# A change to a kernel

A Trainium2 kernel in Tile. Each change is traced through the code before it is run; then its result is given, and at the end why.

## The inputs

From the reference program:

~~~python
D_MODEL = 1024
BATCH = 1
SEQ = 512
DEPTH = 1
CHUNK = 64
D_MIX = D_MODEL
D_MLSTM = D_MIX // 2
N_MLSTM_HEADS = 4
DH_MLSTM = D_MLSTM // N_MLSTM_HEADS
CONV_W = 4
D_GMLP = D_MIX - D_MLSTM
N_GMLP_GROUPS = 8
DG_GMLP = D_GMLP // N_GMLP_GROUPS
GMLP_BLOCK = 128
D_IN = 4 * D_MLSTM + 2 * N_MLSTM_HEADS + 2 * D_GMLP
N_EXPERT_GROUPS = 4
EXPERTS_PER_GROUP = 8
N_EXPERTS = N_EXPERT_GROUPS * EXPERTS_PER_GROUP
TOP_K = 2
D_FF_EXPERT = 512
MOE_BLOCK = 128
EPS = 1e-6
DEPTH_2 = 2
N_MIXERS = 2
N_HGRN_LAYERS = (DEPTH_2 + 1) // 2
N_ATTN_LAYERS = DEPTH_2 // 2
HGRN_EXPAND = 128
HGRN_HEADS = D_MODEL // HGRN_EXPAND
HGRN_KEY_DIM = HGRN_EXPAND
HGRN_VAL_DIM = D_MODEL // HGRN_HEADS
HGRN_QK_WIDTH = HGRN_HEADS * HGRN_KEY_DIM
HGRN_V_WIDTH = HGRN_HEADS * HGRN_VAL_DIM
HGRN_IN_WIDTH = 2 * HGRN_QK_WIDTH + 2 * HGRN_V_WIDTH
HGRN_CHUNK = 64
ATTN_HEAD_DIM = 128
DILATED_GROUPS = ((128, 1), (512, 4), (2048, 16))
HEADS_PER_GROUP = 4
N_GROUPS = len(DILATED_GROUPS)
def setup_inputs(seed=0):
    out = dict(first_inputs(seed))
    for name, value in second_inputs(seed + 1).items():
        if name != "x":
            out[name + "_2"] = value
    return out
def setup_inputs(seed=0):
    import zlib
    import numpy as np
    out = dict(_drawn_inputs(seed))
    spreads = {}
    factors = {'b_igate': 64.0,
     'g_gmlp_v': 128.384,
     'b_spatial': 200.0,
     'b_router_group': 3.001,
     'b_router_expert': 3.042,
     'norm_mix_2': 3.174,
     'norm_ffn_2': 3.084,
     'hgrn_lb_logits_2': 2.816,
     'hgrn_out_norm_2': 4.092,
     'final_norm_2': 7.119}
    for name, (base, spread) in spreads.items():
        noise = np.random.default_rng([zlib.crc32(name.encode()), seed]).standard_normal(out[name].shape)
        drawn = base * np.exp(spread * noise) if base else spread * noise
        out[name] = __import__('jax').numpy.asarray(drawn.astype(out[name].dtype))
    for name, factor in factors.items():
        out[name] = (out[name] * factor).astype(out[name].dtype)
    return out
~~~

## The kernel

This version passes the check below. Parts that the changes do not touch are left out, as marked.

~~~python
from contextlib import ExitStack
import math
import numpy as np
import concourse.bass as bass
import concourse.tile as tile
from concourse import mybir
import concourse._compat as _compat
def _warn_once_fixed(msg, *args, **kwargs):
    pass
_compat.warn_once_per_call_stack = _warn_once_fixed
_compat.log.warn_once_per_call_stack = _warn_once_fixed
FT = mybir.dt.float32
# ... lines 13 to 19 left out
PSUM = bass.MemoryType.PSUM
# ... lines 21 to 24 left out
class Kern:
    def __init__(s, tc, a):
        s.tc, s.nc, s.a = tc, tc.nc, a
        s.slot = 0
    def after(s, later, earlier):
        s.tc.add_manual_dep(later.ins, earlier.ins.name,
                            mybir.DependencyInfo(mybir.DependencyClass.NoSync, mybir.DependencyReason.DATA),
                            reason="issue order")
    def rsqrt(s, ss, scale, n, out=None, pool=None):
# ... lines 34 to 43 left out
        for _ in range(3):
# ... lines 45 to 51 left out
    def evac_split(s, H, L, src, g=None, eng=None, then=None):
        eng = eng or s.nc.vector
        if g is None:
            return s.nc.scalar.copy(H, src), eng.tensor_sub(L, src, H.bitcast(FT))
        else:
            r = s.nc.scalar.activation(H, src, AF.Copy, scale=g)
            if then:
                s.after(r, then)
            if eng is s.nc.vector:
                eng.scalar_tensor_tensor(L, src, g, H.bitcast(FT), op0=OP.mult, op1=OP.subtract)
            else:
                s.nc.scalar.activation(src, src, AF.Copy, scale=g)
                eng.tensor_sub(L, src, H.bitcast(FT))
    def wload(s, src, parts=None, w=None):
        if w is not None:
            s.nc.sync.dma_start(w, src)
# ... lines 68 to 70 left out
        if tag is None:
            w = []
            for i, nm in enumerate(("wH", "wL")):
                t = s.whl.tile([128, 1024], FR, name=nm)
                t = t.bitcast(FT)
                w.append(t)
# ... lines 77 to 79 left out
            w = pool.tile([128, 2048], FT, name="raw", tag=tag, bufs=1)
            to = [w[:, 0:1024], w[:, 1024:2048]]
        if parts is not None:
            for i in range(2):
                parts[i].append((to[i], src[:, i * 1024:(i + 1) * 1024]))
        elif tag is None:
            for i in range(2):
                s.nc.sync.dma_start(to[i], src[:, i * 1024:(i + 1) * 1024])
        else:
            s.nc.sync.dma_start(w, src)
        return w
    def wgain(s, src):
        pool, tag = s.slots[s.slot % len(s.slots)]
        s.slot += 1
        w = pool.tile([128, 2048], FT, name="raw", tag=tag, bufs=1)
        return s.row_bcast(w[:, 0:1024], src, 1024)
# ... lines 96 to 99 left out
    def wsplit(s, w, u, g=None, eng=None, then=None):
        with s.tc.high_priority(offset=s.ahead):
            H = s.whl.tile([128, 1024], FR, name="wH", bufs=s.wbufs)
# ... lines 103 to 114 left out
    def transpose_rows(s, h, i, x, halves=(0, 4), turns=None):
        nc = s.nc
        for k in halves:
            ps = s.ps.tile([128, 4, 128], FT, name="aux")
            for kk in range(4):
                t = nc.tensor.transpose(ps[:, kk, :], h[:, i, (k + kk) * 128:(k + kk + 1) * 128], s.ident)
                if turns is not None:
                    turns.append(t)
# ... lines 123 to 125 left out
    def row_scales(s, h, rc, i, c=None, then=None, halves=False):
# ... lines 127 to 135 left out
        else:
            r = nc.scalar.activation(sq, h[:, i], AF.Square, accum_out=ss)
            if then:
                s.after(r, then)
        s.rsqrt(ss, 1.0 / 1024, 1, out=rc[:, c:c + 1])
        return r
    def finish(s, h, pool, gain, out):
# ... lines 143 to 146 left out
            r = s.small.tile([128, 1], FT, name="r1")
# ... lines 148 to 151 left out
        def store(i, o, r, then=None):
            c, rows = split[i], slice(i * 128, (i + 1) * 128)
            if c:
                t = nc.scalar.activation(o[:, :c], o[:, :c], AF.Copy, scale=r)
                if then:
                    s.after(t, then)
# ... lines 158 to 163 left out
        o2, r2, _ = scale(2)
# ... lines 165 to 167 left out
    def spread(s, rc, pool, then=None):
        ps = s.ps.tile([128, 4, 128], FT, name="aux")
        for i in range(4):
            t = s.nc.tensor.transpose(ps[:, i], rc[:, i:i + 1].to_broadcast([128, 128]), s.ident)
            if then:
                s.after(t, then)
        rb = pool.tile([128, 512], FT, name="rb")
        s.nc.scalar.copy(rb, ps.rearrange("p a b -> p (a b)"))
        return rb
    def norm_x(s, h):
        x = s.split_x()
        rc = s.small.tile([128, 4], FT, name="rc", bufs=2)
        with s.tc.high_priority(offset=400):
            for i in range(4):
                s.transpose_rows(h, i, x)
# ... lines 183 to 191 stand in the diff
        out = []
        for _ in range(4):
            o = s.pm.tile([128, 512], FT, name="mm")
            out.append(o)
        aH, aL = act
        n = len(units) * 2
        W = dict(pre or {})
        def split(ui):
            if ui not in W:
                w, u = units[ui]
                W[ui] = s.wsplit(w, u, None if g is None else g[:, 2 * ui:2 * ui + 2])
            return W[ui]
        seen = [0] * 4
        s.mms = []
        for k, j in order or [(k, j) for k in range(n) for j in range(4)]:
# ... lines 207 to 217 left out
            for p, (l, r) in enumerate(ops):
                s.mms.append(nc.tensor.matmul(out[j], l, r, start=(seen[j] == 0 and p == 0),
# ... lines 220 to 222 left out
    def add_h(s, h, i, n, o, rc=None):
        hs = h[:, i, n * 512:(n + 1) * 512]
        with s.tc.high_priority(offset=s.evac):
# ... lines 226 to 229 left out
    def out_rows(s, h, w, act, k0=0, rc=None):
# ... lines 231 to 233 left out
        for i in range(4):
            js = slice(i * 128, (i + 1) * 128)
            for n in range(2):
                o = s.pm.tile([128, 512], FT, name="mm")
# ... lines 238 to 243 left out
    def out_tiles(s, h, ws, act, rc=None):
        W = [[s.wsplit(w, u) for u in range(2)] for w in ws]
        aH, aL = act
        for i in range(4):
            js = slice(i * 128, (i + 1) * 128)
            for n in range(2):
                o = s.pm.tile([128, 512], FT, name="mm")
                for k in range(4):
                    H, L = W[n][k // 2]
                    c = slice(k % 2 * 512, k % 2 * 512 + 512)
                    for p, (l, r) in enumerate(((aH, H), (aH, L), (aL, H))):
                        s.nc.tensor.matmul(o, l[:, k, js], r[:, c], start=(k == 0 and p == 0), stop=(k == 3 and p == 2))
                s.add_h(h, i, n, o, rc)
    def out_half(s, h, n, w, act, ks, rc=None, tiles=False):
        order = [(k, i) for i in range(4) for k in range(4)] if tiles else None
        o = s.dense(unit_list([w]), act, True, ks=ks, order=order)
# ... lines 260 to 266 stand in the diff
        return s.row_bcast(t, src, n)
def mixer(s, h, later):
    nc, a, tc = s.nc, s.a, s.tc
    v = nc.vector
    cst = s.mx
    x = s.split_x()
    parts = [[], []]
    Wv = [s.wload(a["w_in"][0], parts)]
    def rows(i):
        nc.sync.dma_start(h[:, i], a["x"][i * 128:(i + 1) * 128])
    rows(0)
    for i, p in enumerate(parts):
        nc.sync.dma_start(*p[0])
    for i in range(1, 4):
        rows(i)
    Wv.append(s.wload(a["w_in"][1]))
    zero = s.wk.tile([128, 512], BF, name="zero", tag="row")
    v.memset(zero, 0.0)
    def idle(n, then=None):
        pz = s.ps.tile([128, 512], FT, name="aux")
        for i in range(n):
            t = nc.tensor.matmul(pz, zero[:, 0:128], zero, start=True, stop=True)
            if then:
                s.after(t, then)
        return t
    g1 = s.col(cst, a["norm1_g"], 8, "g1")
    rc = s.small.tile([128, 4], FT, name="rc", bufs=2)
    s.turned = idle(9)
    turns, copied, pre = [], [], {}
    for i in range(4):
        copied.append(s.transpose_rows(h, i, x, turns=turns)[0])
        if not i:
            for r in turns:
                s.after(r, s.turned)
            idle(4, turns[-1])
# ... lines 302 to 320 stand in the diff
                            channel_multiplier=-1)
    va = cst.tile([128, 4, 4, 130], FT, name="va")
    v.memset(va[:, :, :, 128:130], 1.0)
    first = [(k + kk, i) for k in (0, 4) for i in range(4) for kk in range(4)]
    o = s.dense(unit_list(Wv), x, True, g=g1, order=first, pre=pre)
    for i in range(1, 4):
        for r in turns[8 * i:8 * i + 8]:
            s.after(r, s.mms[12 * i - 7])
    for i in range(4):
        nc.scalar.activation(va[:, i, :, 0:128], o[i].rearrange("p (h d) -> p h d", h=4), AF.Copy, scale=rc[:, i:i + 1])
    rb = s.spread(rc, cst)
    qk = cst.tile([128, 8, 512], FT, name="qk")
    xp = s.wk.tile([128, 2, 515], FT, name="xpad", tag="big", bufs=2)
    v.memset(xp[:, :, 0:3], 0.0)
    for c in range(2):
        o = s.dense(unit_list([s.wload(a["w_in"][2 * c + 2 + i]) for i in range(2)]), x, False, g=g1)
        for j in range(4):
# ... lines 338 to 341 left out
            v.tensor_scalar(acc, xq[:, 3:515], cv[:, f, 3:4], None, op0=OP.mult)
            for i in range(3):
                v.scalar_tensor_tensor(acc, xq[:, i:i + 512], cv[:, f, i:i + 1], acc, op0=OP.mult, op1=OP.add)
            nc.scalar.activation(qk[:, f], acc, AF.Silu)
    later()
    wH = s.whl.tile([128, 8, 128], FR, name="wH")
    wL = s.whl.tile([128, 8, 128], FR, name="wL")
    for k in range(8):
        s.evac_split(wH[:, k], wL[:, k], wif[:, k], g1[:, k:k + 1])
    gp = s.pm.tile([128, 512], FT, name="mm")
# ... lines 352 to 356 left out
    for b, dst in ((0, ir), (1, lf)):
        v.tensor_mul(dst, gp[32 * b:32 * b + 4], rb[32 * b:32 * b + 4])
        v.tensor_scalar(dst, dst, bif[0:4, b:b + 1], None, op0=OP.add)
# ... lines 360 to 363 left out
    ab = s.wk.tile([4, 512], FT, name="row")
    v.tensor_scalar(ab, lf, 0.0, None, op0=OP.min)
    t = s.wk.tile([4, 512], FT, name="row")
    v.scalar_tensor_tensor(t, ab, 2.0, lf, op0=OP.mult, op1=OP.subtract)
    nc.scalar.activation(t, t, AF.Exp)
    nc.scalar.activation(t, t, AF.Ln, bias=1.0)
    v.tensor_sub(lf, ab, t)
    M = cst.tile([4, 512], FT, name="M")
    v.tensor_tensor_scan(M, lf, ir, 0.0, op0=OP.add, op1=OP.max)
    ones = s.wk.tile([4, 512], FT, name="row")
    v.memset(ones, 1.0)
    rowA, colB = [], cst.tile([128, 4, 4], FT, name="colB")
    pc = s.ps.tile([128, 8, 4], FT, name="aux")
    for J in range(4):
        n = 512 - 128 * J
        r = s.wk.tile([4, 512], FT, name="rowA", tag="row")[:, :n]
        v.tensor_tensor_scan(r, ones[:, :n], lf[:, 128 * J:], 0.0, op0=OP.mult, op1=OP.add)
        cb = s.wk.tile([4, 128], FT, name="cb")
        v.tensor_sub(cb, ir[:, 128 * J:128 * J + 128], r[:, 0:128])
        v.tensor_sub(r, r, M[:, 128 * J:])
# ... lines 384 to 391 stand in the diff
    nc.scalar.activation(eM, pc[:, 4:8], AF.Exp, scale=-1.0)
    z = so.rearrange("p i (h d) -> p i h d", h=4)
    nq = cst.tile([128, 4, 4], FT, name="nq")
    for hd in range(4):
        PT = []
        for J in range(4):
            n = 512 - 128 * J
            S = s.ps.tile([128, 512], FT, name="aux")
            nc.tensor.matmul(S[:, :n], qk[:, 4 + hd, 128 * J:128 * J + 128], qk[:, hd, 128 * J:], start=True, stop=True)
            R = s.ps.tile([128, 512], FT, name="aux")
            nc.tensor.matmul(R[:, :n], sel[:, hd], rowA[J], start=True, stop=True)
            E = s.wk.tile([128, 512], FT, name="t2")
            nc.scalar.activation(E[:, :n], R[:, :n], AF.Exp, bias=colB[:, J, hd:hd + 1])
            nc.gpsimd.affine_select(E[:, 0:128], E[:, 0:128], pattern=[[1, 128]], compare_op=OP.is_ge, fill=0.0,
                                    base=0, channel_multiplier=-1)
            pt = s.wk.tile([128, n], FT, name=f"pt{J}")
            v.scalar_tensor_tensor(pt, S[:, :n], 128.0 ** -0.5, E[:, :n], op0=OP.mult, op1=OP.mult)
            PT.append(pt)
        for I0 in (0, 2):
            N = s.ps.tile([128, 2, 130], FT, name="aux")
            for I in (I0, I0 + 1):
                for J in range(I + 1):
                    nc.tensor.matmul(N[:, I - I0], PT[J][:, (I - J) * 128:(I - J + 1) * 128], va[:, J, hd],
                                     start=(J == 0), stop=(J == I))
# ... lines 416 to 425 left out
    for i in range(4):
        v.scalar_tensor_tensor(vg[:, i], vg[:, i], vr[:, i:i + 1], gv, op0=OP.mult, op1=OP.mult)
# ... lines 428 to 448 left out
    def y_T(src, k0):
        for e in range(4):
            ps = s.ps.tile([128, 512], FT, name="aux")
            for i in range(4):
                nc.tensor.transpose(ps[:, i * 128:(i + 1) * 128], src[:, i, e * 128:(e + 1) * 128], s.ident)
            s.evac_split(yT[0][:, k0 + e], yT[1][:, k0 + e], ps, gy[:, k0 + e:k0 + e + 1])
# ... lines 455 to 459 left out
    for g in range(8):
        gs = slice(g * 64, (g + 1) * 64)
        mx = s.ps.tile([128, 4, 64], FT, name="aux")
        nc.tensor.matmul(mx, wsp[:, g], vg[:, :, gs], start=True, stop=True)
        v.scalar_tensor_tensor(u[:, :, gs], mx, bs[:, g:g + 1], u[:, :, gs], op0=OP.add, op1=OP.mult)
# ... lines 465 to 476 left out
def pack_mixer(I):
# ... lines 478 to 484 left out
    wif = np.zeros((128, 8, 128), np.float32)
    wif[:, :, 0:4] = w[:, 2048:2052].reshape(8, 128, 4).transpose(1, 0, 2)
    wif[:, :, 32:36] = w[:, 2052:2056].reshape(8, 128, 4).transpose(1, 0, 2)
    d["w_if"] = wif
    d["b_if"] = c(np.stack([I["b_igate"][0], I["b_fgate"][0]], 1))
    d["conv"] = c(I["conv_qk"][0].reshape(4, 8, 128).transpose(2, 1, 0))
    d["g_y"] = c(np.concatenate([I["g_mlstm_out"][0], I["g_gmlp_out"][0]]).reshape(8, 128).T)
    d["g_gmlp_v"] = I["g_gmlp_v"][0]
    d["norm1_g"] = c(I["norm1_g"][0].reshape(8, 128).T)
    d["b_sp"] = c(I["b_spatial"][0].T)
    d["w_sp"] = c(I["w_spatial"][0].transpose(2, 0, 1))
    wo = I["w_out"][0].reshape(2, 4, 128, 2, 512).transpose(0, 3, 2, 1, 4)
    d["w_out"] = c(wo.reshape(4, 128, 2048))
    e = np.zeros((36, 4, 128), np.float32)
    for i in range(4):
        e[i, i] = e[32 + i, i] = 1
# ... lines 501 to 518 stand in the diff
    nc.gpsimd.tensor_copy(order[:, 0], tab[:, 2])
    nc.gpsimd.tensor_scalar(starts, tab[:, 0, 0:32], 1.0 / 128, None, op0=OP.mult)
    for k in range(8):
        v.tensor_scalar(wr[:, k], wr[:, k], g2[:, k:k + 1], None, op0=OP.mult)
    nc.gpsimd.memset(s.sd, 0.0)
    nc.gpsimd.tensor_copy(s.sd[:, :, 1], tab[:, 1, 0:4])
    nc.gpsimd.tensor_scalar(s.sd[:, :, 5], tab[:, 1, 0:4], -1024.0, None, op0=OP.add)
    return g2, wr, brt, tab, io, order, starts
def moe(s, h, tables, early):
    nc, a, tc = s.nc, s.a, s.tc
    v = nc.vector
    mo, wk, late, sd = s.mo, s.wk, s.late, s.sd
    g2, wr, brt, tab, io, order, starts = tables
    row = tab[:, 0]
    eid, movable, twice = row[:, 32:64], tab[:, 1, 32:64], tab[:, 1, 64:96]
    strict, ones = order[:, 0], order[:, 1]
# ... lines 535 to 538 left out
        return (late if other else s.rt).tile([128, 8, 128], FT, name="xg", bufs=1)
    first = [s.pm.tile([128, 4, 128], FT, name="gu", bufs=2) for _ in range(2)]
    rc = s.small.tile([128, 4], FT, name="rc", bufs=2)
    def columns(i):
        xt = features(i == 3)
        if i == 3:
            s.row_scales(h, rc, i)
        pt = []
        for k in (0, 4):
            ps = s.ps.tile([128, 4, 128], FT, name="aux")
            for kk in range(4):
                pt.append(nc.tensor.transpose(ps[:, kk, :], h[:, i, (k + kk) * 128:(k + kk + 1) * 128], s.ident))
            if k and i == 3:
                v.tensor_copy(xt[:, 4:8], ps)
            else:
                nc.scalar.copy(xt[:, k:k + 4], ps)
# ... lines 555 to 561 stand in the diff
    def in_order(*groups):
        for g, n in zip(groups, groups[1:]):
            for m in n:
                s.after(m, g[-1])
    lg, pen, l1 = T("lg", 4, 36), T("pen", 4, 4), T("l1", 4, 32)
    A = T("A", 4, 32, dt=BF)
    E = T("E", 2, 4, 32)
    gm, m1, m2, sm = T("gm", 4), T("m1", 4), T("m2", 4), T("sm", 3, 4)
    gl = lg[:, :, 0:4]
    def choose(i, pl):
        c = slice(i, i + 1)
        def maximum(x, powers, m, e, f):
            v.tensor_reduce(m[:, c], x, axis=AX.X, op=OP.max)
            v.scalar_tensor_tensor(e, x, m[:, c], powers, op0=OP.is_equal, op1=OP.mult, accum_out=sm[:, f, c])
        def first(out, e, f, op):
            v.tensor_scalar(out, e, 2.0, sm[:, f, c], op0=OP.mult, op1=op)
        l, p = l1[:, i], pen[:, i]
        v.scalar_tensor_tensor(lg[:, i], pl, rc[:, c], brt, op0=OP.mult, op1=OP.add)
        maximum(gl[:, i], row[:, 96:100], gm, p, 0)
        first(p, p, 0, OP.is_le)
        v.scalar_tensor_tensor(l.rearrange("p (g e) -> p g e", g=4), p[:, :, None].to_broadcast([128, 4, 8]), -1e30,
                               lg[:, i, 4:36].rearrange("p (g e) -> p g e", g=4), op0=OP.mult, op1=OP.add)
        for r, m in enumerate((m1, m2)):
            e = E[:, r, i]
            maximum(l, row[:, 64:96], m, e, 1 + r)
            first(e, e, 1 + r, OP.is_gt)
            if r == 0:
                v.scalar_tensor_tensor(l, e, -2e30, l, op0=OP.mult, op1=OP.add)
        return v.tensor_add(A[:, i], E[:, 0, i], E[:, 1, i])
    eg, pg, d, q = T("eg", 4, 4), T("pg", 4), T("d", 4), T("q", 4)
    def weigh(then, ranked):
        s.after(v.tensor_tensor(eg, gl, gm[:, :, None].to_broadcast([128, 4, 4]), op=OP.subtract), then)
        s.after(nc.scalar.activation(eg, eg, AF.Exp), ranked)
        s.after(v.tensor_sub(d, m2, m1), then)
        s.after(nc.scalar.activation(d, d, AF.Exp), ranked)
        s.after(nc.scalar.copy(sd[:, :, 0], rc), ranked)
        def rest(then):
            first = wk.tile([128, 4, 32], FT, name="first", tag="pq", bufs=1)
            v.tensor_tensor(first, E[:, 0], eid[:, None, :].to_broadcast([128, 4, 32]), op=OP.mult)
            v.tensor_reduce(sd[:, :, 2], first, axis=AX.X, op=OP.add)
            s.after(v.tensor_reduce(pg, eg, axis=AX.X, op=OP.add), then)
# ... lines 603 to 608 left out
    slot, sq = T("slot", 2, 4), T("sq", 5, 2, 4)
# ... lines 610 to 613 left out
        return wk.tile([128, 4, 128], FT, name="oh", bufs=2)
    oh = onehots()
    def place(i):
        p = s.pm.tile([128, 2, 32], FT, name="dn", bufs=4)
        for j in range(i + 1):
            t = nc.tensor.matmul(p[:, 0], strict if j == i else ones, A[:, j], start=(j == 0), stop=(j == i))
            s.after(t, s.turned)
        if i == 3:
            for j in range(4):
                nc.tensor.matmul(p[:, 1], ones, A[:, j], start=(j == 0), stop=(j == 3))
        c = nc.scalar.copy(rank[:, i], p[:, 0])
        if i == 3:
            c = nc.scalar.copy(rank[:, 4], p[:, 1])
        for e in range(2):
            r = v.scalar_tensor_tensor(oh[:, i, 64 * e:64 * e + 64], io[:, 0:64], rank[:, i, e:e + 1],
                                       A[:, i, e:e + 1].to_broadcast([128, 64]), op0=OP.is_equal, op1=OP.mult)
        return r, c
    def side_of(oh, then=None):
        ps = s.pm.tile([128, 16], FT, name="dn", bufs=4)
        for i in range(4):
            s.turned = nc.tensor.matmul(ps, oh[:, i], sd[:, i], start=(i == 0), stop=(i == 3))
            if then:
                s.after(s.turned, then)
        k = wk.tile([128, 16], FT, name="kept", bufs=3)
        nc.scalar.copy(k, ps)
# ... lines 639 to 647 left out
    def in_pair(p):
        return at_slots(sq[:, p // 4], io[:, 128 * (p % 4):128 * (p % 4) + 128], 128)
    def prepare(p, oh, then):
        side = side_of(oh, then)
        at = wk.tile([128, 1], I32, name="at", bufs=2)
        v.tensor_scalar(at, side[:, 5:6], 1024.0, None, op0=OP.add)
        nc.gpsimd.indirect_dma_start(xs[p % 2], None, s.rows, bass.IndirectOffsetOnAxis(ap=at, axis=0),
                                     bounds_check=511, oob_is_err=False)
        return side
    def pick(i):
        for k in range(8):
            t = nc.tensor.matmul(first[k // 4][:, k % 4], h[:, i, k * 128:(k + 1) * 128], oh[:, i],
                                 start=(i == 0 and k % 4 == 0), stop=(i == 3), skip_group_check=True)
            s.after(t, s.turned)
        s.turned = t
    out = s.mms
    pls, pt, mm = [], [], []
    for i in range(4):
        nc.gpsimd.dma_start(s.rows[i * 128:(i + 1) * 128], h[:, i])
        xt, t = columns(i)
        pt.append(t)
        p, t = logits(i, xt)
        pls.append(p)
        mm.append(t)
# ... lines 672 to 682 stand in the diff
        key, e0, hit, fl = T("key", 32), T("e0", 1), T("hit", 32), T("fl", 1)
        r = v.scalar_tensor_tensor(key, cn, float(CAP), eid, op0=OP.is_gt, op1=OP.mult)
        s.after(r, last)
        v.tensor_reduce(e0, key, axis=AX.X, op=OP.max)
        v.scalar_tensor_tensor(hit, eid, e0, movable, op0=OP.is_equal, op1=OP.mult, accum_out=fl)
        mv, by = T("mv", 32), T("by", 1)
        v.tensor_scalar(by, e0, -1.0, float(TWICE), op0=OP.mult, op1=OP.add)
        v.scalar_tensor_tensor(mv, twice, fl, hit, op0=OP.mult, op1=OP.subtract)
        v.tensor_scalar(mv, mv, by, -1.0, op0=OP.mult, op1=OP.mult)
        v.tensor_add(mv, eid, mv)
        nb, oe, ob = T("nb", 32), T("oe", 32), T("ob", 32)
        past = wk.tile([128, 32, 512 // CAP - 1], FT, name="past", tag="pq", bufs=1)
        v.tensor_tensor(past, cn[:, :, None].to_broadcast([128, 32, 512 // CAP - 1]),
                        row[:, None, 1:512 // CAP].to_broadcast([128, 32, 512 // CAP - 1]), op=OP.is_gt)
        v.tensor_reduce(nb, past, axis=AX.X, op=OP.add)
        v.tensor_sub(nb, nb, hit)
        v.tensor_tensor_scan(oe, io[:, 1:2].to_broadcast([128, 32]), nb, 0.0, op0=OP.mult, op1=OP.add)
# ... lines 700 to 716 left out
        q = wk.tile([128, 2, 4, 32], FT, name="pq", tag="pq", bufs=1)
# ... lines 718 to 720 left out
        last = v.tensor_tensor(sq, f[:, None].to_broadcast([128, 5, 2, 4]),
                               tab[:, 1, 100:105, None, None].to_broadcast([128, 5, 2, 4]), op=OP.subtract)
        s.after(v.tensor_scalar(slot, f, -float(NE * CAP), None, op0=OP.add), last)
        ei = T("ei", NB + 1 + NE, p=1, dt=I32)
        r = v.tensor_copy(ei[:, NB + 1:], mv[0:1])
        s.after(r, last)
        s.after(v.tensor_copy(ei[:, NB:NB + 1], oe[0:1, 31:32]), last)
# ... lines 728 to 730 left out
        s.after(v.tensor_copy(pairs[0:64], m2_[0:64, :, 0]), last)
        s.after(v.tensor_copy(pairs[64:128], m2_[64:128, :, 1]), last)
        def blocks(then):
# ... lines 734 to 736 left out
            s.after(v.tensor_tensor(b1, ob[:, None, :].to_broadcast([128, NB, 32]), bb, op=OP.is_le), then)
            s.after(v.tensor_tensor(b2, oe[:, None, :].to_broadcast([128, NB, 32]), bb, op=OP.is_gt), then)
# ... lines 739 to 751 left out
    def turn(x, side, e, odd, between):
        xg = features(odd)
        for k in (0, 4):
            ps = s.ps.tile([128, 4, 128], FT, name="aux")
            then = s.turned
            for kk in range(4):
                s.turned = nc.tensor.transpose(ps[:, kk], x[:, (k + kk) * 128:(k + kk + 1) * 128], s.ident)
                s.after(s.turned, then)
# ... lines 760 to 764 left out
    def prepare_over(oh, then=None):
        side = side_of(oh, then)
        at = wk.tile([128, 1], I32, name="at", bufs=2)
        v.scalar_tensor_tensor(at, side[:, 5:6], 2.0, tab[:, 1, 110:111], op0=OP.mult, op1=OP.add)
        x = wk.tile([128, 512], FT, name="xo", tag="pq", bufs=1)
        nc.gpsimd.memset(x, 0.0)
        nc.gpsimd.indirect_dma_start(x, None, s.rows.rearrange("t (b n) -> (t b) n", b=2),
                                     bass.IndirectOffsetOnAxis(ap=at, axis=0), bounds_check=1023, oob_is_err=False)
        return x, side
    def over_slots(sl):
        return at_slots(sl, io[:, 0:CAP], CAP)
    def turn_over(x, side, e):
        xg = features(False)
        ps = s.ps.tile([128, 4, 128], FT, name="aux")
        then = s.turned
        for k in range(4):
            s.turned = nc.tensor.transpose(ps[:, k], x[:, k * 128:(k + 1) * 128], s.ident)
            s.after(s.turned, then)
# ... lines 783 to 785 left out
    def hidden(pg_, pu, ax, m, between=None):
# ... lines 787 to 790 left out
        pt = s.ps.tile([128, 4, 128], FT, name="aux")
        for f in range(4):
            s.turned = nc.tensor.transpose(pt[:, f, :m], sg[:m, f * 128:(f + 1) * 128], s.ident[:m, :m])
            if last:
                s.after(s.turned, last)
        hT = late.tile([128, 4, 128], FT, name="hT", bufs=1)
        nc.scalar.copy(hT[:, :, :m], pt[:, :, :m])
        ot = late.tile([128, 512], FR, name="ot", bufs=2)
        v.tensor_scalar(ot[:m], io[:m], ax[:m, 1:2], None, op0=OP.is_equal)
# ... lines 800 to 805 left out
    def scatter(n, y, ot, m, then=None, add_then=None):
        for i in range(4):
            pc = s.pm.tile([128, 512], FT, name="dn", bufs=4)
            for k, r in enumerate(y):
                t = nc.tensor.matmul(pc, ot[:m, i * 128:(i + 1) * 128], r[:m], start=(k == 0), stop=(k == 1))
                if then:
                    s.after(t, then)
            s.add_h(h, i, n, pc)
            if add_then:
                s.after(s.added, add_then)
# ... lines 816 to 823 left out
    def gate_up():
        return [s.pm.tile([128, 512], FT, name="gu", bufs=2) for _ in range(2)]
    def mlp(cur, W, extra, then, midway):
# ... lines 827 to 830 left out
        for w in range(2):
            for k in range(8):
                for b, ww in enumerate(W):
                    t = nc.tensor.matmul(gu[w][64 * b:64 * b + 64], xg[:, k, 64 * b:64 * b + 64],
                                         s.part(ww[w][k // 4], k % 4), start=(k == 0), stop=(k == 7))
                    if not k and s.done:
                        s.after(t, s.done)
# ... lines 838 to 843 left out
        mid = flush(1, s.turned)
        y = []
        for n in range(2):
            pd = s.pm.tile([128, 512], FT, name="dn", bufs=4)
            for f in range(4):
                for b, ww in enumerate(W):
                    m = nc.tensor.matmul(pd[64 * b:64 * b + 64], hT[:, f, 64 * b:64 * b + 64], s.part(ww[2][n], f),
                                         start=(f == 0), stop=(f == 3))
                    if not n and not f:
                        s.after(m, mid)
            y.append(weighted(pd, ax, 128))
        s.done = m
        if start:
            s.turned = m
            r = then()
            s.done = s.turned
# ... lines 860 to 863 left out
    def fold_pair(inner):
        if inner:
            return [late.tile([64, 512], FT, name="fold", tag="ot", bufs=2) for _ in range(2)]
        return [s.junk.tile([64, 512], FT, name="fold", tag="junk"), wk.tile([64, 512], FT, name="fold", tag="pq", bufs=1)]
    def fold(ps, t):
        nc.scalar.copy(t, ps[64:128])
        v.tensor_add(t, ps[0:64], t)
        return t
    def half_sums(xg, part, w, t):
        ps = s.pm.tile([128, 512], FT, name="dn", bufs=4)
# ... lines 874 to 878 left out
    def rest(gu, ax, part, inner=False):
        hT, ot = hidden(*gu, ax, CAP, flush)
        room = fold_pair(inner)
        for n in range(2):
            pd = s.pm.tile([128, 512], FT, name="dn", bufs=4)
# ... lines 884 to 888 left out
    def loads(E2):
        W = [([None] * 2, [None] * 2, [None] * 2) for _ in range(2)]
        def load(w, hf, b, e):
            src = a[("w_gate", "w_up", "w_down")[w]][bass.ds(e, 1), hf].rearrange("a p n -> p (a n)")
            W[b][w][hf] = s.wload(src)
        return W, [lambda w=w, hf=hf, b=b, e=e: load(w, hf, b, e)
                   for w in range(3) for hf in range(2) for b, e in enumerate(E2)]
    def overflow_block(it):
# ... lines 897 to 903 left out
        e = nc.values_load(ei[0:1, bass.ds(it, 1)], engines=(ET.SP,), min_val=0, max_val=NE - 1,
# ... lines 905 to 907 left out
        def part(w, hf, k):
            t = late.tile([128, 512], FR, name="piece", tag=("yH", "yL")[len(pieces) % 2], bufs=2)
            t = t.bitcast(FT)
            pieces.append(t)
            src = a[("w_gate", "w_up", "w_down")[w]][bass.ds(e, 1), hf].rearrange("a p n -> p (a n)")
            nc.sync.dma_start(t, src[:, k * 512:(k + 1) * 512])
# ... lines 914 to 928 left out
    with tc.high_priority(offset=400):
        for k, ps in enumerate(first):
            gains(xg, 4 * k, ps, 128)
    ei, ef, places, pairs, blocks, last = slots(placed)
# ... lines 933 to 935 left out
    cur = [xg, None]
    oh, oh0 = in_pair(1), oh
    side = None
    extra = nx = xo = s.done = None
    for p in range(16):
        if p == 15:
            s.slots, s.slot = s.slots[:-len(s.own)], s.slot % len(s.slots)
        E2 = nx
        if p < 15:
            nx = [expert(NB + 3 + 2 * p + b) for b in range(2)] if p else (2, 3)
        if p == 1:
            W = W1
            for l in ls[ahead:]:
                l()
        elif p:
# ... lines 951 to 957 stand in the diff
                overflow_block(it)
        over = 2 * p + 2 == TWICE
        if over:
            oh = over_slots(sq[:, 4])
        elif 0 < p < 14:
            oh = in_pair(p + 2)
        def then():
            if p == 15:
                return None, None
            r = turn(xs[(p + 1) % 2], side, pairs[:, p + 1:p + 2], p % 2 == 0,
                     lambda: prepare(p + 2, oh if p else in_pair(2), s.turned) if p < 14 else None)
            return r, turn_over(*xo, places[0:CAP, TWICE:TWICE + 1]) if over else None
        def midway(w, k, t):
            nonlocal side, oh, xo
            if p == 0 and (w, k) == (0, 3):
# ... lines 973 to 986 left out
def pack_moe(I):
# ... lines 988 to 992 left out
    d["w_rt"] = c(np.concatenate([I["w_router_group"][0], I["w_router_expert"][0]], 1).reshape(8, 128, 36).transpose(1, 0, 2))
    d["b_rt"] = np.concatenate([I["b_router_group"][0], I["b_router_expert"][0]])
# ... lines 995 to 1005 left out
    t[:, 1, 64 + TWICE] = 1
    t[:, 2] = np.triu(np.ones((128, 128)), 1)
    d["moe_tab"] = t
    d["iota512"] = np.tile(np.arange(512, dtype=np.float32), (128, 1))
# ... lines 1010 to 1048 left out
def between(s, h, gbc):
    x = s.split_x()
    first = None
    with s.tc.high_priority(offset=400):
# ... lines 1053 to 1058 left out
    r1 = s.small.tile([128, 4], FT, name="rc", bufs=2)
    r2 = s.small.tile([128, 4], FT, name="rc", bufs=2)
    for i in range(4):
        s.row_scales(h, r1, i, then=first)
# ... lines 1063 to 1067 left out
def hgrn(s, h, gain, x, rc):
    nc, v, a = s.nc, s.nc.vector, s.a
    cst, wk, hp = s.hc, s.wk, s.hp
    lt = cst.tile([128, 3, 8], FT, name="lt")
    nc.scalar.dma_start(lt, a["lb"])
    lm = cst.tile([128, 8], FT, name="lm")
    s.after(v.tensor_tensor(lm, lt[:, 0], lt[:, 1], op=OP.max), s.xdone)
    v.tensor_tensor(lm, lm, lt[:, 2], op=OP.max)
    v.tensor_sub(lt, lt, lm[:, None, :].to_broadcast([128, 3, 8]))
    nc.scalar.activation(lt, lt, AF.Exp)
    ls = cst.tile([128, 8], FT, name="ls")
    v.tensor_add(ls, lt[:, 1], lt[:, 2])
    oml = cst.tile([128, 8], FT, name="oml")
    v.tensor_add(lm, ls, lt[:, 0])
    v.reciprocal(lm, lm)
    lb = cst.tile([128, 8], FT, name="lb")
    v.tensor_mul(lb, lt[:, 0], lm)
# ... lines 1085 to 1094 left out
    for i in range(4):
        t = cst.tile([128, 4, 128], FT, name=f"pair{i}")
        nc.gpsimd.memset(t[64:128, :, 0:64], 0.0)
        pairs.append(t)
    def load(c):
        return [s.wload(a["hgrn_w"][2 * c + i]) for i in range(2)]
    def features(u):
# ... lines 1102 to 1108 left out
        if Y:
            yT.append(finish(Y.pop()))
        hd = []
        for j in range(2):
            col = slice(2 * u + j, 2 * u + j + 1)
            b = hp.tile([128, 512], FT, name="b", bufs=4)
            with s.tc.high_priority(offset=s.evac):
# ... lines 1116 to 1120 left out
            hd.append([None, kt, None, b])
        for j in range(2):
            q = hp.tile([128, 512], FT, name="qs", bufs=4)
            with s.tc.high_priority(offset=s.evac):
# ... lines 1125 to 1127 left out
        for j in range(2):
            col = slice(2 * u + j, 2 * u + j + 1)
            q, kt, _, b = hd[j]
# ... lines 1131 to 1147 left out
    def scores(q, k, ck, b):
# ... lines 1149 to 1156 left out
        ps = s.ps.tile([128, 4, 64], FT, name="aux")
        products(ps, k, q)
        v.tensor_mul(A, ps, dg[:, None, :].to_broadcast([128, 4, 64]))
        for lv, w in enumerate((1, 2, 4, 8, 16, 32, 64)):
# ... lines 1161 to 1169 left out
            ps = s.ps.tile([128, 4, 64], FT, name="aux")
            if w == 32:
# ... lines 1172 to 1176 left out
                for p in range(2):
                    rows = slice(64 * p, 64 * p + 32)
                    nc.scalar.copy(A[rows, :, 32:64], ps[rows, :, 32:64])
# ... lines 1180 to 1182 left out
            else:
# ... lines 1184 to 1186 left out
                nc.scalar.copy(P[0:64, :, 64:128], ps[0:64])
                nc.scalar.copy(P[0:64, :, 0:64], A[0:64])
                nc.scalar.copy(P[64:128, :, 64:128], A[64:128])
# ... lines 1190 to 1203 left out
        for p0 in (0, 3):
            ps = s.ps.tile([128, 3, 128], FT, name="aux")
# ... lines 1206 to 1208 left out
            nc.scalar.copy(C[:, p0:p0 + 3], ps)
        return P, C
    blocks = {1: ((0, 0),), 2: ((1, 1), (0, 3)), 3: ((2, 2), (1, 4), (0, 5))}
    def read(j, ABC, vt, gs, ss):
        P, C = ABC
        hs = slice(j * 128, (j + 1) * 128)
        po = s.ps.tile([128, 4, 128], FT, name="aux")
        for I in range(4):
            cross = blocks.get(I, ())
            for n, (J, p) in enumerate(cross):
                nc.tensor.matmul(po[:, I], C[:, p], vt[:, J, hs], start=(n == 0), stop=False)
# ... lines 1220 to 1226 left out
    def finish(Y):
        yT = hp.tile([128, 2, 512], FR, name="hyH", bufs=2), hp.tile([128, 2, 512], FR, name="hyL", bufs=2)
        for j in range(2):
            ps = s.ps.tile([128, 4, 128], FT, name="aux")
            for i in range(4):
                nc.tensor.transpose(ps[:, i], Y[j][:, i], s.ident)
# ... lines 1233 to 1237 left out
    for u in range(4):
        hd = features(u)
        S = [scores(*hd[j]) for j in range(2)]
# ... lines 1241 to 1244 left out
        Y.append([read(j, S[j], vt, gs, ss) for j in range(2)])
# ... lines 1246 to 1250 left out
def attn(s, h, gain, x, rc):
    nc, v, a = s.nc, s.nc.vector, s.a
    cst, wk, hp = s.hc, s.wk, s.hp
# ... lines 1254 to 1264 left out
    pt = s.ps.tile([128, 4, 128], FT, name="aux")
    for r in range(4):
        nc.tensor.transpose(pt[:, r], rb.rearrange("p (u r) -> p r u", r=4)[:, r], s.ident)
    v.tensor_copy(rp, pt[:, :, 0])
    def rope(ps, dst):
        t = wk.tile([128, 512], FT, name="t2", bufs=s.t2)
        nc.scalar.copy(t[0:64], ps[64:128])
        nc.scalar.copy(t[64:128], ps[0:64])
# ... lines 1273 to 1278 left out
    def weigh(g, j, q, k):
        nk = 2 if g == 0 else 1
        S = wk.tile([128, 4, nk, 128], FT, name="S", tag="big" if g == 0 else "t2", bufs=2 if g == 0 else s.t2)
        if g == 0:
            for n0 in (0, 2):
                ps = s.ps.tile([128, 2, 2, 128], FT, name="aux")
# ... lines 1285 to 1293 left out
        else:
            ps = s.ps.tile([128, 4, 128], FT, name="aux")
# ... lines 1296 to 1313 left out
    def turn(g, j, S):
        nk = 2 if g == 0 else 1
        for e in range(nk):
            ps = s.ps.tile([128, 4, 128], FT, name="aux")
            n0 = 1 if (nk == 2 and e == 0) else 0
            for n in range(n0, 4):
                nc.tensor.transpose(ps[:, n], S[:, n, e], s.ident)
            t = hp.tile([128, 4, 128], FT, name="PT", tag="s2", bufs=s.s2)
            nc.scalar.copy(t[:, n0:], ps[:, n0:])
            PT[g, j, e] = t
    for g in range(3):
        qk = []
        for kind in range(2):
            i0 = (kind * 3 + g) * 2
            o = s.dense(unit_list([s.wload(a["attn_w"][i0 + i]) for i in range(2)]), x, False, g=gain)
            for j in range(4):
                t = hp.tile([128, 512], FT, name="qk", tag="s2", bufs=s.s2)
                with s.tc.high_priority(offset=100):
                    rope(o[j], t)
                qk.append(t)
        last = None
        for j in range(5):
            S = weigh(g, j, qk[j], qk[4 + j]) if j < 4 else None
            if j > 0:
                turn(g, j - 1, last)
            last = S
    rows = {}
    for st, src in (("m", mx), ("l", ls)):
        for g in range(3):
            ps = s.ps.tile([128, 512], FT, name="aux")
            for n in range(4):
                nc.tensor.transpose(ps[0:4, n * 128:(n + 1) * 128], src[:, g, n], s.ident)
            t = hp.tile([4, 512], FT, name="row", tag="s2", bufs=s.s2)
            if g == 0:
                nc.scalar.copy(t, ps[0:4])
            else:
                nc.scalar.copy(t.rearrange("p (u r) -> p r u", r=4), ps[0:4].rearrange("p (r u) -> p r u", r=4))
            rows[st, g] = t
    M = hp.tile([4, 512], FT, name="rowM", tag="s2", bufs=s.s2)
    v.tensor_tensor(M, rows["m", 0], rows["m", 1], op=OP.max)
    v.tensor_tensor(M, M, rows["m", 2], op=OP.max)
    for g in range(3):
        v.tensor_sub(rows["m", g], rows["m", g], M)
        nc.scalar.activation(rows["m", g], rows["m", g], AF.Exp, scale=sc)
        v.tensor_mul(rows["l", g], rows["l", g], rows["m", g])
    v.tensor_add(M, rows["l", 0], rows["l", 1])
    v.tensor_add(M, M, rows["l", 2])
    v.reciprocal(M, M)
    for g in range(3):
        v.tensor_mul(rows["m", g], rows["m", g], M)
        t = hp.tile([36, 512], FR, name="row", tag="s2", bufs=s.s2)
# ... lines 1365 to 1368 left out
    for g in range(3):
# ... lines 1370 to 1373 left out
        for i in range(4):
            t = hp.tile([128, 512], FT, name="vt", tag="s2", bufs=s.s2)
            nc.scalar.activation(t, o[i], AF.Copy, scale=(rc if g == 0 else rp)[:, i:i + 1])
            vt.append(t)
        V.append(vt)
    for g in range(3):
# ... lines 1380 to 1385 left out
        for j in range(4):
            pb = s.ps.tile([128, 512], FT, name="aux")
            nc.tensor.matmul(pb, sel[:, j], rows["w", g], start=True, stop=True)
            bc = wk.tile([128, 512], FT, name="t2", bufs=s.t2)
            nc.scalar.copy(bc, pb)
            po = s.ps.tile([128, 4, 128], FT, name="aux")
# ... lines 1392 to 1407 left out
def pack_blk2(I):
# ... lines 1409 to 1422 left out
    for l in range(2):
        w, wd = I["ffn_w_in_2"][l], I["ffn_w_down_2"][l]
        ps = []
        for q in range(5):
            ps += [half(w[:, 512 * q:512 * q + 512]), half(w[:, 2816 + 512 * q:2816 + 512 * q + 512])]
        ps.append(half(np.concatenate([w[:, 2560:2816], w[:, 5376:5632]], 1)))
        d[f"ffn_w{l}"] = np.concatenate(ps)
        ps = [out(wd[512 * q:512 * q + 512]) for q in range(5)]
        ps.append(rows(wd[2560:]))
        d[f"ffn_d{l}"] = np.concatenate(ps)
    d["norms"] = c(np.stack([I["norm_mix_2"][0], I["norm_ffn_2"][0], I["norm_mix_2"][1], I["norm_ffn_2"][1], I["final_g"]])
# ... lines 1434 to 1449 left out
    ang = (inv[:, None] * pos[None]).astype(np.float32)
    r = np.zeros((128, 2, 512), np.float32)
    r[:64, 0] = r[64:, 0] = np.cos(ang)
    r[:64, 1] = -np.sin(ang)
    r[64:, 1] = np.sin(ang)
    d["rope"] = r
    qi, ki = np.arange(128)[:, None], np.arange(128)[None]
    am = np.full((128, 4, 128), -1e30, np.float32)
    am[:, 0][ki >= qi] = 0
    am[:, 1][ki <= qi] = 0
    am[:, 2][(ki <= qi) & ((qi - ki) % 4 == 0)] = 0
    d["attn_mask"] = am
    return d
def build(tc, a, out):
    s, nc = Kern(tc, a), tc.nc
# ... lines 1465 to 1470 stand in the diff
            return c.enter_context(tc.tile_pool(name=name, bufs=bufs, reuse_waits="tile", **kw))
        cst = pool(top, "cst")
        s.small = pool(top, "small", 3)
        s.junk = pool(top, "junk")
        raw = pool(top, "raw")
        own = [(raw, f"r{i}") for i in range(3)]
        s.whl = pool(top, "whl", 3)
        h = cst.tile([128, 4, 1024], FT, name="h")
        s.sd = cst.tile([128, 4, 16], FT, name="sd")
        dram = pool(top, "dram", space=bass.MemoryType.DRAM)
        s.rows = dram.tile([512, 1024], FT, name="rows")
        s.ident = cst.tile([128, 128], FT, name="ident")
# ... lines 1483 to 1489 stand in the diff
            s.rt = pool(c1, "rt")
            with ExitStack() as c:
                s.slots = own
                s.xp, s.wk, s.mx = pool(c, "xp1"), pool(c, "wk1", 2), pool(c, "mx")
# ... lines 1494 to 1499 stand in the diff
                s.own = own
                s.slots = s.spare + [None] * 3 + own
                s.slot = 0
                s.late, s.mo, s.wk = pool(c, "late", 2), pool(c, "mo"), pool(c, "wk2", 2)
                s.pm, s.ps = pool(c, "pm2", space=PSUM), pool(c, "ps2", 2, space=PSUM)
                def early():
                    s.slots, s.slot = own, 0
                    parts = [[], []]
                    s.first = [s.wload(a["hgrn_w"][0], parts)]
                    for p in parts:
                        nc.sync.dma_start(*p[0])
                    s.first.append(s.wload(a["hgrn_w"][1]))
                    s.gbc = s.wgain(a["final_g"])
                    s.pre = {}
                    presplit(0)
                def presplit(i, then=None):
                    s.ahead = 0
                    s.pre[i] = s.wsplit(*unit_list(s.first)[i], gn[:, 0, 2 * i:2 * i + 2], None if i else nc.gpsimd, then)
# ... lines 1518 to 1520 left out
        s.slots = own
        s.slot = 0
        with ExitStack() as c:
            s.xp = pool(c, "xp3")
            s.pm, s.ps = pool(c, "pm3", 5, space=PSUM), pool(c, "ps3", 3, space=PSUM)
            s.t2, s.s2 = 5, 28
            for l, mixing in enumerate((hgrn, attn)):
                with ExitStack() as cc:
                    s.hp, s.hc, s.wk = pool(cc, f"hp{l}"), pool(cc, f"hc{l}"), pool(cc, f"wk{l}", 2)
                    x, rc = between(s, h, s.gbc) if l == 0 else s.norm_x(h)
                    mixing(s, h, gn[:, 2 * l], x, rc)
                with ExitStack() as cc:
                    s.hp = pool(cc, f"hf{l}")
                    if l == 1:
                        gs = pool(cc, "fn")
                        gbc = s.bcast(gs, a["final_norm"], 1024, bufs=1)
                    ffn(s, h, gn[:, 2 * l + 1], a[f"ffn_w{l}"], a[f"ffn_d{l}"])
                    if l == 1:
                        with tc.high_priority(offset=400):
                            s.finish(h, gs, gbc, out)
def pack(inputs):
    I = {k: np.asarray(v) for k, v in inputs.items()}
    d = {"x": np.ascontiguousarray(I["x"][0]), "ident": np.eye(128, dtype=np.float32)}
# ... lines 1544 to 1561 left out
~~~

## The check

Each version is built for the chip and then run in the instruction-level simulator with its race detector on. The run must end, and the outputs must be finite and agree with the reference within bounds. A version can fail by a data race, a semaphore race, a deadlock, NaN or inf, wrong values, a read of memory that it has not written, or a refusal by the build. The simulator fills memory that was never written with NaN and refuses most reads of bytes that still belong to an earlier tile. Tile gives a tile its slot at its first write; tiles of one tag take their slots in the order in which the code first writes them, while other ready work may be reordered; a deadlock over slots is found when the kernel is built. The race detector takes semaphore waits and drains, with what follows from them, as order. Queue order serves between TensorE's matmuls and transposes, except in the row-tile case below; on another engine it does not order a compute instruction's write after an earlier compute instruction's read, whatever the distance. It also counts as data races, when nothing orders them, two engines on one PSUM bank and 32-partition quadrant, reads included; two matmuls from different row tiles of one tiling mode into one bank and quadrant; and two Pool instructions in which different Q7 cores both read or both write the same 16 partitions, the cores being counted from each operand's start partition. A wait on an engine's compute instruction covers its earlier compute instructions. Most reads of SBUF or PSUM bytes last written under another tensor's name are refused, padding included.

## Change 1, to the kernel above

~~~diff
--- before.py
+++ after.py
@@ -183,9 +183,13 @@
         for i in range(4):
             s.row_scales(h, rc, i)
         return x, rc
+    def table(s, t, src):
+        t = s.nc.scalar.dma_start(t, src)
+        if s.hold:
+            s.after(t, s.hold)
     def col(s, pool, src, n, name):
         t = pool.tile([128, n], FT, name=name)
-        s.nc.scalar.dma_start(t, src)
+        s.table(t, src)
         return t
     def dense(s, units, act, token_major, ks=None, blocks=False, g=None, order=None, pre=None):
         nc = s.nc
@@ -260,7 +264,7 @@
         for i in range(4):
             s.add_h(h, i, n, o[i], rc)
     def row_bcast(s, t, src, n):
-        s.nc.scalar.dma_start(t, bass.AP(tensor=src.tensor, offset=src.offset, ap=[[0, 128], [1, n]]))
+        s.table(t, bass.AP(tensor=src.tensor, offset=src.offset, ap=[[0, 128], [1, n]]))
         return t
     def bcast(s, pool, src, n, tag="big", bufs=3):
         t = pool.tile([128, n], FT, name="bc", tag=tag, bufs=bufs)
@@ -302,19 +306,20 @@
             pre = {u: s.wsplit(Wv[0], u, g1[:, 2 * u:2 * u + 2], None, copied[0] if u else None) for u in range(2)}
     for i in range(4):
         s.row_scales(h, rc, i, then=copied[i])
+    s.hold = copied[3]
     cv = cst.tile([128, 8, 4], FT, name="cv")
-    nc.scalar.dma_start(cv, a["conv"])
+    s.table(cv, a["conv"])
     wif = s.wk.tile([128, 8, 128], FT, name="wif", tag="big", bufs=2)
-    s.after(nc.scalar.dma_start(wif, a["w_if"]), copied[3])
+    s.table(wif, a["w_if"])
     bif = cst.tile([4, 2], FT, name="bif")
-    nc.scalar.dma_start(bif, a["b_if"])
+    s.table(bif, a["b_if"])
+    gv = s.bcast(cst, a["g_gmlp_v"], 512, "gv", 1)
     gy = cst.tile([128, 8], FT, name="gy")
-    nc.scalar.dma_start(gy, a["g_y"])
+    s.table(gy, a["g_y"])
     bs = cst.tile([128, 8], FT, name="bs")
-    nc.scalar.dma_start(bs, a["b_sp"])
+    s.table(bs, a["b_sp"])
     wsp = cst.tile([128, 8, 128], FT, name="wsp")
-    s.after(nc.scalar.dma_start(wsp, a["w_sp"]), copied[3])
-    gv = s.bcast(cst, a["g_gmlp_v"], 512, "gv", 1)
+    s.table(wsp, a["w_sp"])
     sel = cst.tile([36, 4, 128], FR, name="sel")
     nc.gpsimd.dma_start(sel, a["sel36"])
     nc.gpsimd.affine_select(wsp, wsp, pattern=[[0, 8], [1, 128]], compare_op=OP.is_ge, fill=0.0, base=0,
@@ -384,8 +389,10 @@
         rs = cst.tile([36, n], FR, name=f"rowA{J}")
         nc.gpsimd.memset(rs.bitcast(FT), 0.0)
         s.evac_split(rs[0:4], rs[32:36], r)
-        nc.tensor.transpose(pc[:, J, :], cb, s.ident[0:4, 0:4])
-        nc.tensor.transpose(pc[:, 4 + J, :], M[:, 128 * J:128 * J + 128], s.ident[0:4, 0:4])
+        turn = nc.tensor.transpose(pc[:, J, :], cb, s.ident[0:4, 0:4])
+        if J == 1:
+            s.after(turn, idle(7, turned))
+        turned = nc.tensor.transpose(pc[:, 4 + J, :], M[:, 128 * J:128 * J + 128], s.ident[0:4, 0:4])
         rowA.append(rs)
     v.tensor_copy(colB, pc[:, 0:4])
     eM = cst.tile([128, 4, 4], FT, name="eM")
@@ -501,18 +508,18 @@
     d["sel36"] = e
     return d
 NE, CAP, NB = 32, 64, 16
-TWICE = 22
+TWICE = 14
 def moe_tables(s):
     nc, a, v, rt = s.nc, s.a, s.nc.vector, s.rt
     g2 = s.col(rt, a["norm2_g"], 8, "g2")
     wr = rt.tile([128, 8, 36], FT, name="wr")
-    nc.scalar.dma_start(wr, a["w_rt"])
+    s.table(wr, a["w_rt"])
     brt = rt.tile([128, 36], FT, name="brt")
-    nc.scalar.dma_start(brt, bass.AP(tensor=a["b_rt"].tensor, offset=a["b_rt"].offset, ap=[[0, 128], [1, 36]]))
+    s.table(brt, bass.AP(tensor=a["b_rt"].tensor, offset=a["b_rt"].offset, ap=[[0, 128], [1, 36]]))
     tab = rt.tile([128, 3, 128], FT, name="tab")
-    nc.scalar.dma_start(tab, a["moe_tab"])
+    s.table(tab, a["moe_tab"])
     io = rt.tile([128, 512], FT, name="io")
-    nc.scalar.dma_start(io, a["iota512"])
+    s.table(io, a["iota512"])
     order = rt.tile([128, 2, 128], BF, name="order")
     starts = rt.tile([128, 32], BF, name="starts")
     nc.gpsimd.memset(order[:, 1], 1.0)
@@ -555,7 +562,14 @@
         return xt, pt
     def logits(i, xt):
         pl = s.ps.tile([128, 36], FT, name="aux") if i < 2 else s.pm.tile([128, 36], FT, name="dn", bufs=4)
-        mm = [nc.tensor.matmul(pl, xt[:, k], wr[:, k], start=(k == 0), stop=(k == 7)) for k in range(8)]
+        if i == 2:
+            lt = s.pm.tile([36, 128], FT, name="dn", bufs=4)
+            mm = [nc.tensor.matmul(lt, wr[:, k], xt[:, k], start=(k == 0), stop=(k == 7)) for k in range(8)]
+            lc = wk.tile([36, 128], FT, name="lc", tag="pq", bufs=1)
+            nc.scalar.copy(lc, lt)
+            mm.append(nc.tensor.transpose(pl, lc, s.ident[0:36, 0:36]))
+        else:
+            mm = [nc.tensor.matmul(pl, xt[:, k], wr[:, k], start=(k == 0), stop=(k == 7)) for k in range(8)]
         if i < 3:
             s.row_scales(h, rc, i)
         return pl, mm
@@ -672,11 +686,15 @@
     in_order(out[:24], pt[0], out[24:36], mm[0], pt[1][:4], out[36:42], pt[1][4:], out[42:], mm[1], pt[2], pt[3], mm[2], mm[3])
     s.turned = mm[3][-1]
     choose(0, pls[0])
-    for i in range(4):
-        placed, ranked = place(i)
-        if i < 3:
-            choose(i + 1, pls[i + 1])
+    choose(1, pls[1])
+    choose(2, pls[2])
+    for i in (0, 2):
+        place(i)
+        placed, ranked = place(i + 1)
+        if not i:
+            choose(3, pls[3])
         pick(i)
+        pick(i + 1)
     weigh_rest = weigh(placed, ranked)
     def slots(last):
         cn = rank[:, 4]
@@ -951,7 +969,7 @@
             W, l_ = loads(E2)
             for l in l_:
                 l()
-        if p == 15:
+        if p == 13:
             flush()
             nrem = nc.values_load(ei[0:1, NB:NB + 1], min_val=0, max_val=NB - 1, skip_runtime_bounds_check_because=why)
             with tc.For_i(0, nrem, 1) as it:
@@ -1465,6 +1483,7 @@
     s.ahead = 300
     s.logits_first = 400
     s.evac = 100
+    s.hold = None
     s.wbufs = 3
     with ExitStack() as top:
         def pool(c, name, bufs=1, **kw):
@@ -1483,7 +1502,7 @@
         nc.scalar.dma_start(s.ident, a["ident"])
         gn = cst.tile([128, 5, 8], FT, name="gn")
         def tables():
-            nc.scalar.dma_start(gn, a["norms"])
+            s.table(gn, a["norms"])
             nc.vector.tensor_mul(gn[:, 0], gn[:, 0], gn[:, 4])
             return moe_tables(s)
         with ExitStack() as c1:
@@ -1494,6 +1513,7 @@
                 s.pm, s.ps = pool(c, "pm1", 5, space=PSUM), pool(c, "ps1", 3, space=PSUM)
                 rt = []
                 mixer(s, h, lambda: rt.append(tables()))
+                s.hold = None
             with ExitStack() as c:
                 more = pool(c, "raw2", side="right")
                 s.spare = [(more, f"m{i}") for i in range(11)]
~~~

### Trace

1. The diff, in order.
- `table`/`col`/`row_bcast`: ACT-queue loads go through one helper, with an optional NoSync edge to `s.hold`.
- Mixer loads: `s.hold = copied[3]`; `gv` moves ahead of `gy`, `bs` and `wsp`.
- `rowA` loop: the transposes get names, and at J = 1 `idle(7, turned)` runs (tile `zero`, tag "row" of `s.wk`; `pz`, tag "aux").
- `TWICE` goes from 22 to 14; the `moe_tables` loads go through `table`.
- `logits`, i = 2: new `lt` (PSUM "dn"), `lc` (tag "pq"), and a transpose into `pl`.
- `place`/`choose`/`pick`: regrouped in pairs.
- Overflow loop: moves from p = 15 to p = 13.
- `build`: `s.hold = None` at the start and after the mixer; the `gn` load goes through `table`.

2. Loads. `if s.hold: s.after(t, s.hold)` reads `s.hold`, which `build` sets to None before any load; `g1` is loaded before `s.hold = copied[3]` and gets no edge. Inside `table` the local `t` is rebound to the DMA instruction, while `col` and `row_bcast` return their own tile. Could the edge form a cycle? `copied[3]` evacuates transposes of `h`, which comes from SP-queue DMAs and needs none of the held tables. Two of the old loads already had this edge. `gv` uses `cst` with its own tag "gv", so its move changes no slot. This closes.

3. `rowA` loop, first the names. At J = 0, `turn` is a transpose and `turned` the transpose of `M[:, 0:128]`. At J = 1, `idle(7, turned)` runs before `turned` is rebound, so the name is defined. `pz` takes an "aux" slot; `ps1` has 3 and `pc` holds one, so it has room as far as the printed lines show.

4. Next, what `idle` reads: `nc.tensor.matmul(pz, zero[:, 0:128], zero, ...)`. The tile is `zero = s.wk.tile([128, 512], BF, name="zero", tag="row")`. Is it still held, and at whose cost? `s.wk` in this scope is `pool(c, "wk1", 2)`, so tag "row" has two slots. Among the printed lines, `idle(9)` and `idle(4, turns[-1])` at the start of the mixer used `zero`; the new call is a reader much later. A tile's release depends on all its accessors, so `zero` now keeps its slot until the seven matmuls of J = 1 have run.

5. Which other tiles of tag "row" are written between? In code order:
- `ab = s.wk.tile([4, 512], FT, name="row")`, first written by `v.tensor_scalar(ab, lf, 0.0, ...)`.
- `t = s.wk.tile([4, 512], FT, name="row")`, first written by `v.scalar_tensor_tensor(t, ab, 2.0, lf, ...)`.
- `ones`, name "row".
- `r` per J, `name="rowA", tag="row"`.

Is the tag really the name where no tag is given? The explicit `tag="row"` on `zero` and on `rowA` serves to share with the tiles named "row", and `cst`, a pool with bufs 1, holds many live tiles told apart only by name. So they share the two slots.

6. Slots by hand with the change:
- `zero` takes slot 0 at its memset.
- `ab` takes slot 1.
- `t` needs a slot at its first write. `ab` cannot be freed, since that very instruction reads it and `v.tensor_sub(lf, ab, t)` reads it again. `zero` cannot be freed until `idle(7, turned)`.

Before the change `zero` was free by then, and `ab` with `t`, then `ones` with one `r`, fit the two slots.

7. Can `idle(7, ...)` run ahead of `t`? Inside it, `if then: s.after(t, then)` puts each matmul behind `turned`, the J = 0 transpose of `M[:, 0:128]`. `M` comes from `v.tensor_tensor_scan(M, lf, ir, ...)`, which reads the `lf` that `v.tensor_sub(lf, ab, t)` wrote. That subtraction reads `t` after the Exp and Ln. The chain is: `t` waits for `zero`'s slot, `zero` for the idle matmuls, these for `turned`, `turned` for `M`, `M` for `lf`, and `lf` for `t`. It is a cycle. Lines 360-363 are left out, but another "row" tile there would only add demand.

8. Could reordering or the scheduler escape it? The edge to `turned` is an issue-order edge, and those from `turned` to `M`, `M` to `lf` and `lf` to `t` are data dependencies. No ready instruction frees a "row" slot: the holders are `zero` and `ab`, both pinned. The cycle depends on neither data nor timing.

9. `logits(2)`: the matmul gives `wr[:, k].T @ xt[:, k]`, [36, 128], 512 bytes per partition in one bank. `lc` is written on 36 partitions by ScalarE, which may read PSUM. The transpose with `ident[0:36, 0:36]` gives [128, 36] in `pl`. "dn" first writes are `lt`, `pl` of 2, `pl` of 3, `p` of place 0: four slots. Place 1 then takes `lt`'s slot, free after the copy. `in_order` chains `mm[3]` behind the transpose, which waits for `lc`. No cycle here.

10. Pairs: `place(1)` needs `A[:, 0:2]`, written by `choose(0)` and `choose(1)`; `place(3)` needs `choose(3)`, which precedes it. `pick(0)` still issues the `start` matmuls of both banks before `pick(1)` accumulates, held by `s.turned`. `placed, ranked` end as those of `place(3)`. This closes.

11. `TWICE` = 14: `over` is now true at p = 6, even as 10 was, so the parity of `turn` and `xs` is kept. `mv` swaps position `e0` with 14, above the fixed experts 0 to 3 of the first two pairs. The packed flag `t[:, 1, 64 + TWICE]` follows the constant.

12. Loop at p = 13: `turn` at p = 12 passes `odd` true, so the current `xg` is in `late`, as at p = 15; "kept" has three slots for pair 14 and the overflow block. Where `blocks` is called lies in left-out lines, so nothing is claimed from it.

13. Weighing: the "row" cycle of steps 4 to 8 is certain on every schedule and is met when the kernel is built, ahead of any simulated value. The other hunks show no fault in their printed lines. The forecast is a deadlock over the slots of tag "row", found at the build.

Verdict before the run: it deadlocks (chance of passing: 4 in 100).

### Result

The version deadlocked.

~~~text
DeadlockException: Deadlock detected!
Tile row_920 (needed by I-921, InstTensorScalarPtr from kernel.py::372) is waiting for a slot of tag 'row' (without tag= or offset=, a tile's tag is its name) of pool 'wk1' (bufs=2); all of that tag's slots are held by row_918, zero_107.
Tile raw_2262 (needed by I-2263, InstDMACopy from kernel.py::89) is waiting for a slot of tag 'r1' of pool 'raw' (bufs=1); all of that tag's slots are held by raw_1681.
Tile raw_2264 (needed by I-2265, InstDMACopy from kernel.py::89) is waiting for a slot of tag 'r2' of pool 'raw' (bufs=1); all of that tag's slots are held by raw_1775.
Tile raw_2260 (needed by I-2261, InstDMACopy from kernel.py::89) is waiting for a slot of tag 'r0' of pool 'raw' (bufs=1); all of that tag's slots are held by raw_1841.
Tile wH_1715 (needed by I-1717, InstTensorCopy from kernel.py::55) is waiting for a slot of tag 'wH' (without tag= or offset=, a tile's tag is its name) of pool 'whl' (bufs=3); all of that tag's slots are held by wH_1621, wH_1649, wH_1687.
If the tiles on a line above must be live at the same time, raise bufs= for their tag or give some of them another tag.
  line 1578, in kernel: with tile.TileContext(nc) as tc:
~~~

## Trying a fix

Steps 4 to 8 found this fault: `zero_107` and `row_918`, the tile `ab`, hold both slots of tag 'row' in pool 'wk1', while `row_920`, the tile `t`, waits at line 372. The 'raw' and 'wH' waits likely follow from it. A repair must keep `zero` outside tag 'row'.

~~~diff
--- before.py
+++ after.py
@@ -285,5 +285,5 @@
         rows(i)
     Wv.append(s.wload(a["w_in"][1]))
-    zero = s.wk.tile([128, 512], BF, name="zero", tag="row")
+    zero = s.wk.tile([128, 512], BF, name="zero", tag="pt0")
     v.memset(zero, 0.0)
     def idle(n, then=None):
~~~

Both 'row' slots return to `ab` and `t`, then `ones` and `r`. Tag 'pt0' has two 2 KiB slots and is otherwise first written in the head loop, so the 1 KiB `zero` adds no space. The first head takes the free slot; the second waits only for the idle matmuls, which need no head. The cycle is gone. The risk is a fault in the moved overflow loop or the paired routing that the build had not reached. Chance of passing: 73 in 100.

The patched version passed the check.

The pass confirms that `zero` under tag 'pt0' ends the slot cycle for the check; the patched version was not run on a chip. The patch cures the fault and keeps every hunk, `idle(7, turned)` included. That 'pt0' is "otherwise first written in the head loop" is likely, as it rests partly on left-out lines. The sentence that a repair must keep `zero` outside tag 'row' was too strict: the message also offers more bufs, if there is room for 2 KiB more per partition, and without `idle(7, turned)` the slot of `zero` is free early, as before the change.

## Why change 1 failed

The rule that decides the case is that a tile gives up its slot only after its last accessor. The message bears it out: `zero` is still listed as a holder, although its early readers need nothing from the tiles that wait.

Before the change the printed reads of `zero` were `idle(9)` and `idle(4, turns[-1])`, both early, so its slot was free by the time `ab` and `t` needed two.

On a chip. The build stops while the instructions are being ordered, so no program exists and nothing reaches a chip.

The trace in hindsight. The forecast was right. Steps 4 to 7 decided it, and the run names the tag, the holders and the waiter that they give.

Step 7 noted that some lines between are left out and rested nothing on them. Step 12 left open where `blocks` is called. The pass of the patched version settles for the check what steps 2, 3 and 9 to 12 examined, since those hunks stay in it.

To carry over. When a change adds a late reader to an early tile, look up the tile's tag and bufs, and list the same-tag tiles first written before that reader; if the reader depends on one of them, count whether the slots suffice.
